# A change to a kernel

A Trainium2 kernel in Tile. Each change is traced through the code before it is run; then its result is given, and at the end why.

## The inputs

From the reference program:

~~~python
D_MODEL = 1024
BATCH = 1
SEQ = 1024
DEPTH = 1
CHUNK = 64
SUB = 16
N_SUB = CHUNK // SUB
EPS = 1e-6
A_HEADS = 8
A_DK = 128
A_KEY = A_HEADS * A_DK
A_DV = D_MODEL // A_HEADS
B_HEADS = 4
B_KEY = D_MODEL // 2
B_DK = B_KEY // B_HEADS
B_DV = D_MODEL // B_HEADS
B_RANK = 16
B_GATE_NORM = 16.0
C_HEADS = 8
C_DK = 128
C_KEY = C_HEADS * C_DK
C_DV = D_MODEL // C_HEADS
C_CONV = 4
C_QKV = 2 * C_KEY + D_MODEL
D_FF = 4 * D_MODEL
N_BRANCH = 3
SPLITS = (A_KEY, A_KEY, D_MODEL, D_MODEL,
          B_KEY, B_KEY, D_MODEL, B_RANK, D_MODEL,
          C_QKV, C_HEADS, C_HEADS, D_MODEL,
          N_BRANCH * D_MODEL)
N_IN = 2 * A_KEY + 2 * D_MODEL + 2 * B_KEY + 2 * D_MODEL + B_RANK + C_QKV + 2 * C_HEADS + D_MODEL + N_BRANCH * D_MODEL
_first_inputs = first_inputs
_narrow_inputs = first_inputs
D_MIX = D_MODEL
HEAD_DIM = 64
A_WIDTH = 3 * D_MIX // 8
A_HEADS_2 = A_WIDTH // HEAD_DIM
A_BLOCK = 128
B_WIDTH = 3 * D_MIX // 8
B_HEADS_2 = B_WIDTH // HEAD_DIM
def setup_inputs(seed=0):
    out = dict(first_inputs(seed))
    for name, value in second_inputs(seed + 1).items():
        if name != "x":
            out[name + "_2"] = value
    return out
def setup_inputs(seed=0):
    import zlib
    import numpy as np
    out = dict(_drawn_inputs(seed))
    spreads = {}
    factors = {'norm_mix_g_2': 8.0,
     'a_v_norm_g_2': 8.0,
     'a_spatial_w_2': 2.679,
     'a_spatial_b_2': 8.0,
     'b_conv_b_2': 8.0,
     'b_rg_w_2': 8.0,
     'b_rg_b_2': 64.0,
     'b_ig_w_2': 7.202,
     'b_ig_b_2': 64.0,
     'b_lambda_2': 4.785,
     'c_a_re_2': 64.0,
     'c_a_im_2': 39.048,
     'c_log_dt_2': 6.667,
     'c_b_re_2': 58.112,
     'c_b_im_2': 59.992,
     'c_c_re_2': 57.696,
     'c_c_im_2': 60.248,
     'c_glu_w_2': 7.092,
     'c_glu_b_2': 8.0,
     'mix_out_norm_g_2': 8.0,
     'norm_ffn_g_2': 8.0,
     'router_group_w_2': 4.708,
     'router_group_b_2': 8.0,
     'router_expert_w_2': 5.799,
     'router_expert_b_2': 64.0,
     'expert_w_gate_2': 4.708,
     'expert_w_up_2': 4.353,
     'expert_w_down_2': 4.366,
     'final_norm_g_2': 8.364}
    for name, (base, spread) in spreads.items():
        noise = np.random.default_rng([zlib.crc32(name.encode()), seed]).standard_normal(out[name].shape)
        drawn = base * np.exp(spread * noise) if base else spread * noise
        out[name] = jnp.asarray(drawn.astype(out[name].dtype))
    for name, factor in factors.items():
        out[name] = (out[name] * factor).astype(out[name].dtype)
    return out
~~~

## The kernel

This version passes the check below. Parts that the changes do not touch are left out, as marked.

~~~python
import math
from contextlib import ExitStack
import concourse.bass as bass
import concourse.tile as tile
from concourse import mybir
from concourse._compat import with_exitstack
import concourse._compat as _compat
def _quiet(msg, *args, **kwargs):
    pass
_compat.warn_once_per_call_stack = _quiet
_compat.log.warn_once_per_call_stack = _quiet
F32 = mybir.dt.float32
F32R = mybir.dt.float32r
I32 = mybir.dt.int32
U32 = mybir.dt.uint32
AF = mybir.ActivationFunctionType
OP = mybir.AluOpType
AX = mybir.AxisListType
PSUM = bass.MemoryType.PSUM
DRAM = bass.MemoryType.DRAM
POOL = mybir.EngineType.Pool
PE = mybir.EngineType.PE
T = 1024
D = 1024
NT = 8
EPS = 1e-6
PASSES = ((0, 0), (0, 1), (1, 0))
ORDER = [4 * g + j for j in range(4) for g in range(4)]
def bcast_rows(ap, n, parts=128):
    return bass.AP(tensor=ap.tensor, offset=ap.offset, ap=[[0, parts], [1, n]])
class Kern:
    PRI, PRC = 4000, 8000
    AHEAD = 6
# ... lines 34 to 40 stand in the diff
        s.ctx, s.tc, s.nc, s.A, s.out, s.dbg = ctx, tc, tc.nc, A, out, dbg or {}
        s.clk = 0.0
        s.cst = ctx.enter_context(tc.tile_pool(name="cst", bufs=1))
        s.dr = ctx.enter_context(tc.tile_pool(name="dr", bufs=1, space=DRAM))
        s.pp = ctx.enter_context(tc.tile_pool(name="pp", bufs=1, space=PSUM))
    def emit(s, name, ap, view=None):
# ... lines 47 to 63 left out
        return s.pp.tile([128, 512], F32, name="pl", tag="pl", bufs=2)
# ... lines 65 to 68 left out
    def consts(s):
        nc, cst = s.nc, s.cst
        with s.pool("cw") as w:
            fi = w.tile([128, 128], I32, name="fi")
            nc.gpsimd.iota(fi, pattern=[[1, 128]], base=0, channel_multiplier=0)
            pi = w.tile([128, 128], I32, name="pi")
            nc.gpsimd.iota(pi, pattern=[[0, 128]], base=0, channel_multiplier=1)
            xo = w.tile([128, 128], I32, name="xo")
            nc.vector.tensor_tensor(xo, fi, pi, op=OP.bitwise_xor)
            xf = w.tile([128, 128], F32, name="xf")
            nc.vector.tensor_copy(xf, xo)
            df = w.tile([128, 128], I32, name="df")
            nc.gpsimd.iota(df, pattern=[[1, 128]], base=0, channel_multiplier=-1)
# ... lines 82 to 92 left out
            nc.scalar.copy(s.oner, one)
# ... lines 94 to 97 left out
            for h in (1, 2, 4, 8, 16):
# ... lines 99 to 101 left out
                nc.vector.scalar_tensor_tensor(m, xf, float(2 * h), a, op0=OP.is_lt, op1=OP.mult)
# ... lines 103 to 105 left out
    def rsqrt(s, out, in_, scale, eps, n):
        nc = s.nc
        nc.vector.tensor_scalar(out, in_, scale, eps, op0=OP.mult, op1=OP.add)
        nc.gpsimd.tensor_tensor(out, out, s.mhalf[:out.shape[0], :n], op=OP.pow)
    def split(s, dst, src, n):
        s.nc.scalar.copy(dst[:, 0], src)
        s.nc.vector.tensor_sub(dst[:, 1], src, dst[:, 0].bitcast(F32))
    def piece(s, parts, k, at=None):
# ... lines 114 to 119 left out
        if at is None:
            at = s.wp, "wh", 3
        if isinstance(at, tuple):
            wp, tag, bufs = at
            w = wp.tile([128, 2, 512], F32R, name="wh", tag=tag, bufs=bufs)
        else:
            w = at
        rv = raw.rearrange("p (k n) -> p k n", k=k)[:, :, :off]
        wv = w.rearrange("p a (k n) -> p a k n", k=k)[:, :, :, :off]
        with s.tc.high_priority(s.PRI):
            s.nc.scalar.copy(wv[:, 0], rv)
            s.nc.vector.tensor_sub(wv[:, 1], rv, wv[:, 0].bitcast(F32))
        return w.rearrange("p a (k n) -> p a k n", k=k)
    def wcols(s, ap, *ranges, at=(None,) * 4):
        v = ap.rearrange("(k p) n -> p k n", p=128)
        return [s.piece([v[:, 2 * kp:2 * kp + 2, a:a + n] for a, n in ranges], 2, at[kp])
                for kp in range(4)]
    def run(s, gen):
        for _ in gen:
            pass
    def g_dense_ch(s, hT, W, evac, ths=(0, 1), ns=(0, 1)):
        acc = {}
        for kp in range(4):
            for n in ns:
                for th in ths:
# ... lines 145 to 147 left out
                    for k in range(2):
                        for i, (a, b) in enumerate(PASSES):
# ... lines 150 to 157 left out
    def g_dense_tok(s, hT, W, evac, tps=range(4)):
        acc = {}
        for kp in range(4):
            for tp in tps:
# ... lines 162 to 164 left out
                for j in range(2):
                    t = 2 * tp + j
                    for k in range(2):
                        for i, (a, b) in enumerate(PASSES):
# ... lines 169 to 188 left out
    def drive(s, blocks, queues):
        cur, state = None, [None] * len(queues)
        while True:
            best, moved = None, False
            for n, q in enumerate(queues):
                if state[n] is None:
                    if not q:
                        continue
                    state[n] = [q.pop(0), s.clk, None]
                st = state[n]
                if st[2] is not None:
                    if not st[2]():
                        continue
                    st[1:] = [max(st[1], s.clk), None]
                if st[1] > s.clk:
                    best = st[1] if best is None else min(best, st[1])
                    continue
                w = next(st[0], False)
                if w is False:
# ... lines 208 to 212 left out
            if moved:
                continue
            if cur is None:
                for i, (ok, fn) in enumerate(blocks[:s.AHEAD]):
                    if ok is None or ok():
# ... lines 218 to 220 left out
            if cur is not None:
                if next(cur, False) is False:
                    cur = None
            elif best is not None:
# ... lines 225 to 228 left out
    def to_T(s, src, dst, t4):
        nc = s.nc
        for g in range(2):
            pt = s.psl()
            for k in range(4):
                nc.tensor.transpose(pt[:, k * 128:(k + 1) * 128],
                                    src[:, (4 * g + k) * 128:(4 * g + k + 1) * 128], s.ident)
            pv = pt.rearrange("p (k t) -> p k t", k=4)
            hi = dst[:, 0, 4 * g:4 * g + 4, t4 * 128:(t4 + 1) * 128]
            nc.scalar.copy(hi, pv)
            nc.vector.tensor_sub(dst[:, 1, 4 * g:4 * g + 4, t4 * 128:(t4 + 1) * 128], pv,
                                 hi.bitcast(F32))
    def phase0(s, hT):
        nc, A = s.nc, s.A
        g = s.wk.tile([128, D], F32, name="gain0", tag="Gc", bufs=1)
        nc.scalar.dma_start(g, bcast_rows(A["ln_mix_pre"], D))
        x = A["x"][0].rearrange("(t p) d -> t p d", p=128)
        def norm(t):
            xt = (s.wc, s.wk)[t % 2].tile([128, D], F32, name="xt", tag=("wc", "ia")[t % 2], bufs=3)
            nc.sync.dma_start(xt, x[t])
            h = s.wc.tile([128, D], F32, name="h0", tag="ic", bufs=4)
            r = s.wk.tile([128, 1], F32, name="r0", tag="css", bufs=3)
            nc.scalar.activation(h, xt, AF.Square, accum_out=r)
            s.rsqrt(r, r, 1.0 / D, EPS, 1)
# ... lines 253 to 255 left out
        for t in range(NT):
            nxt = norm(t + 1) if t < NT - 1 else None
# ... lines 258 to 283 left out
    def units(s, hT, w_in, yT_d):
# ... lines 285 to 289 left out
        on = s.on
# ... lines 291 to 295 left out
        def gate(key, tag, off_g, off_m, onorm):
# ... lines 297 to 306 left out
        def first():
            free["ic"] -= 2
            free["ia"] -= 3
            P = P0
            W1 = s.wcols(w_in, (O["c_q"], 128), (O["c_k"], 128),
                         at=(V0[:, 0], V0[:, 1], (s.wk, "wa", 2), (s.wk, "wa", 2)))
# ... lines 313 to 329 left out
        for j in range(4):
            for hh in range(2):
                h = 2 * j + hh
                P = dict(h=h, j=j, hh=hh) if h else P0
# ... lines 334 to 378 left out
    def params1(s):
        nc, A, cst = s.nc, s.A, s.c1
        wk = s.wk
        rows = s.wc.tile([108, 128], F32, name="prow", tag="oc", bufs=1)
# ... lines 383 to 407 left out
        s.on = {}
# ... lines 409 to 412 left out
    def small1(s, hT, w_in, QB):
# ... lines 414 to 450 left out
        nc.scalar.activation(u, u, AF.Exp, scale=-1.0)
# ... lines 452 to 476 left out
        s.rows = s.dr.tile([2, 64, 128], F32, name="rows")
# ... lines 478 to 487 left out
    def decay_b(s):
# ... lines 489 to 493 left out
        for h in range(4):
# ... lines 495 to 497 left out
            for th in range(2):
# ... lines 499 to 501 left out
                mn.append(wk.tile([128, 512], F32, name="gmn", tag="tmp2", bufs=2))
# ... lines 503 to 527 left out
    def finish(s, y, po, cs, dv, G, gc, rho, osc, first):
# ... lines 529 to 533 left out
        nc.vector.tensor_reduce(ss[:, :n], sq[:, :n * dv].rearrange("p (c d) -> p c d", c=n),
                                axis=AX.X, op=OP.add)
# ... lines 536 to 552 left out
        if not first:
            yv = y[:, cs[0]:cs[0] + n, gc:gc + dv]
            nc.gpsimd.tensor_add(yv, yv, tmp[:, :n * dv].rearrange("p (c d) -> p c d", c=n))
    def gla(s, qkf, key, j, vc, dv, gc, osc, first, flush):
# ... lines 557 to 643 left out
        V = s.V
        S = None
        n = 512 // dv
        last = key == ("B", 3)
# ... lines 648 to 678 left out
        V = wk.tile([128, 8, 256], F32, name="V", tag="V", bufs=1)
# ... lines 680 to 728 left out
                o = wk.tile([128, 512], F32, name="yo", tag="te", bufs=s.B_TE)
# ... lines 730 to 737 left out
        nc.scalar.activation(acc, R, AF.Copy, scale=s.cw[:, 3, ci:ci + 1])
# ... lines 739 to 758 left out
    def tok_ss(s, src, keep, ss):
        nc, wk = s.nc, s.wk
        for g in range(2):
# ... lines 762 to 768 left out
            nc.vector.tensor_reduce(ss[:, 4 * g:4 * g + 4], sq.rearrange("p (c d) -> p c d", c=4),
                                    axis=AX.X, op=OP.add)
            yield s.W_T + (0.5 if keep is not None else 0.0)
    def prep_c(s, P):
# ... lines 773 to 779 left out
        be = s.wc.tile([128, 8, 128], F32, name="be", tag="be", bufs=1)
        nc.scalar.dma_start(be.rearrange("p c i -> p (c i)"), bcast_rows(s.rows[1, h * 8], T))
        E = s.wc.tile([128, 8, 128], F32, name="E", tag="E", bufs=1)
# ... lines 783 to 823 left out
    def prep_v(s, P):
        nc, wk = s.nc, s.wk
        h, v = P["h"], P["v"]
        P["B"] = B = s.wc.tile([128, 8, 128], F32, name="Bv", tag="wc", bufs=3)
# ... lines 828 to 835 left out
    def base_inverse(s):
# ... lines 837 to 840 left out
        X = s.wc.tile([128, 8, 32], F32, name="Xt", bufs=1)
# ... lines 842 to 853 left out
    def inverse(s, P):
# ... lines 855 to 859 left out
        X = s.wc.tile([128, 8, 128], F32, name="X", tag="br", bufs=1)
# ... lines 861 to 978 left out
        xt = pool.tile([128, D], F32, name="xr", tag="xr", bufs=2)
# ... lines 980 to 991 left out
    def phase2(s, yT_d, x1_d):
        nc, tc, A = s.nc, s.tc, s.A
        w = A["w_out"][0].rearrange("(k p) n -> p k n", p=128)
        yv = yT_d.rearrange("(k p) t -> p k t", p=128)
# ... lines 996 to 1025 left out
    def phase3(s, hT, x1_d, x2_d):
# ... lines 1027 to 1030 left out
        with s.pool("p3", "right") as pl, s.pool("p3a") as pa:
# ... lines 1032 to 1059 left out
            def rows(fb, nh, at=None):
                return [s.piece([dv[:, 2 * fb + k:2 * fb + k + 1, nh * 512:(nh + 1) * 512]], 1, at)
                        for k in range(2)]
            with s.pool("p3w", "right") as pw:
                at = ((pw, "wu", 8),) * 4
                s.dense_halves(hT, [expand(0, at), expand(1, at)])
            acc = pa.tile([128, 8, D], F32, name="acc")
            for fb in range(16 - s.LATE):
                if fb > 1:
                    s.dense_ch(hT, *expand(fb))
                for nh in range(2):
                    P = rows(fb, nh)
# ... lines 1072 to 1079 left out
            with s.pool("p3b") as pb:
                gp = s.gain(pb, "ln_mlp_post")
                gn = s.gain(pb, "norm_mix_g_2")
                P = [[rows(fb, nh, (pb, "wd", 4 * s.LATE - 2) if nh == 0 or fb < 15 else None)
# ... lines 1084 to 1099 left out
    def s5_tables(s, pl):
        nc, A, cst = s.nc, s.A, s.cst
        V = nc.vector
        src = pl.tile([8, 3, 2, 64], F32, name="s5src")
# ... lines 1104 to 1114 left out
        are, aim, dt = k[:, 0], k[:, 1], k[:, 2]
# ... lines 1116 to 1119 left out
        V.tensor_scalar(t, th, 0.15915494309189535, None, op0=OP.mult)
        V.tensor_scalar(t, t, 12582912.0, None, op0=OP.add)
        V.tensor_scalar(t, t, 12582912.0, None, op0=OP.subtract)
# ... lines 1123 to 1126 left out
        nc.scalar.activation(sh, th, AF.Sin, scale=0.5)
        nc.scalar.activation(em, ex, AF.Tanh, scale=0.5)
        nc.scalar.activation(t, ex, AF.Exp)
        V.scalar_tensor_tensor(em, t, 1.0, em, op0=OP.add, op1=OP.mult)
        s.r8 = cst.tile([128, 8], F32, name="r8")
        nc.scalar.activation(s.r8, ex, AF.Exp, scale=8.0)
        V.tensor_mul(c1, sh, sh)
        V.tensor_scalar(c1, c1, -2.0, None, op0=OP.mult)
        P = pl.tile([128, 2, 9, 8], F32, name="s5P")
        re1, im1 = k[:, 14], k[:, 15]
        V.scalar_tensor_tensor(re1, c1, 1.0, em, op0=OP.add, op1=OP.mult)
        V.tensor_add(re1, re1, c1)
        V.scalar_tensor_tensor(im1, em, 1.0, sn, op0=OP.add, op1=OP.mult)
# ... lines 1140 to 1161 left out
        B = pl.tile([128, 4, 8, 16], F32, name="s5B")
# ... lines 1163 to 1206 left out
        for g4 in range(4):
            ps = s.psl()
            for gi in range(4):
                g = g4 * 4 + gi
                gg, q = divmod(g, 8)
# ... lines 1212 to 1248 left out
    def phase4(s, hT, x2_d, x3_d, hn_d, next_pools):
        nc, tc, A = s.nc, s.tc, s.A
        pl = s.p4
# ... lines 1252 to 1257 left out
        def load_cols(name, n, k=1):
            t = pl.tile([128, k, n], F32, name=name.replace("_2", "p"))
            for i in range(k):
                src = A[name][0] if k == 1 else A[name][0][i]
                nc.scalar.dma_start(t[:, i], src.rearrange("(m p) -> p m", p=128))
            return t
        first = [e9("w9", F32R).rearrange("p a b c -> p (a b c)")[:, :2048]
                 .rearrange("p (n a c) -> p n a c", n=2, a=2) for _ in range(3)]
        first = [(f[:, 0], f[:, 1]) for f in first]
# ... lines 1267 to 1344 left out
        for e in range(2):
            src = A["a_spatial_b_2"][0]
# ... lines 1347 to 1411 left out
    def s5_front(s, pl, t4, e, cx):
        nc = s.nc
        V = nc.vector
# ... lines 1415 to 1420 left out
        X = e("s5X").rearrange("p a q n -> p (a q n)")[:, :2048].rearrange("p (g n) -> p g n", g=16)
        src = cxp_d.rearrange("g (q c) s n -> s c (g q) n", c=16)
# ... lines 1423 to 1452 left out
        V.tensor_tensor_scan(U[0], Rf, a, 0.0, op0=OP.mult, op1=OP.add)
        V.tensor_tensor_scan(U[1], Rf, b, 0.0, op0=OP.mult, op1=OP.add)
# ... lines 1455 to 1465 left out
        def back(dcol, glb):
# ... lines 1467 to 1473 left out
            y_d = s.dr.tile([8, 16, 16, 128], F32, name="s5y_d")
            for g4 in range(4):
                ps = s.psl()
                for gi in range(4):
                    g = g4 * 4 + gi
                    gg, q = divmod(g, 8)
                    o = ps[:, gi * 128:(gi + 1) * 128]
                    x = slice(gg * 64, gg * 64 + 64)
# ... lines 1482 to 1486 left out
                yo = pl.tile([128, 4, 128], F32, name="s5yo", tag="q2", bufs=3)
                nc.scalar.copy(yo, ps.rearrange("p (g n) -> p g n", g=4))
                nc.scalar.dma_start(y_d.rearrange("s c g n -> (s c) g n")[:, g4 * 4:g4 * 4 + 4], yo)
# ... lines 1490 to 1492 left out
            for g in range(2):
                yc = t4("s5yc")
                ycv = yc.rearrange("p (s n) -> p s n", s=8)
                for q in range(8):
                    nc.scalar.dma_start(ycv[q * 16:(q + 1) * 16],
                                        y_d.rearrange("s c g n -> g c s n")[g * 8 + q])
# ... lines 1499 to 1502 left out
                yg.append(yc)
            out = []
            for n in range(2):
                y = t4("s5out")
                yv = y.rearrange("p (n s) -> p s n", s=8)
                for th in range(2):
# ... lines 1509 to 1514 left out
                    nc.scalar.activation(tt, ps, AF.Tanh, scale=0.5, bias=glb[:, 0, n:n + 1])
                    V.scalar_tensor_tensor(yv[:, th * 4:(th + 1) * 4],
# ... lines 1517 to 1519 left out
                out.append(y)
            return out
        yield back
    def project(s, t4, e9, yA, yB, yC, x2_d, x3_d, hn_d, next_pools):
        nc, tc, A, pl = s.nc, s.tc, s.A, s.p4
        V = nc.vector
# ... lines 1526 to 1541 left out
        V.tensor_reduce(fold, s.ident.rearrange("p (j c) -> p c j", j=4)[:, :20], axis=AX.X, op=OP.add)
        lg = s.mo.tile([128, 8, 20], F32, name="lg")
        rn = pl.tile([128, 8], F32, name="rn")
        yT = [s.htile("y2T") for _ in range(2)]
        xv = x2_d.rearrange("(t p) d -> t p d", p=128)
        o1 = []
        def normed(Y, k0, scale, mul):
            acc = t4("ysq")
            for i, y in enumerate(Y):
# ... lines 1551 to 1558 left out
            r = pl.tile([128, 8], F32, name="yr", bufs=3)
            s.rsqrt(r, ps[:, :8], scale, EPS, 8)
            if mul != 1.0:
                V.tensor_scalar(r, r, mul, None, op0=OP.mult)
            for k, y in enumerate(Y, k0):
                for th in range(2):
                    x = slice(th * 512, (th + 1) * 512)
                    hi = yT[th][:, 0, k]
                    nc.scalar.activation(hi, y[:, x], AF.Copy, scale=g[:, k:k + 1])
# ... lines 1568 to 1572 left out
        def add(o, ps, r, t):
            with tc.high_priority(s.PRI):
                V.scalar_tensor_tensor(o, ps, r[:, t:t + 1], o, op0=OP.mult, op1=OP.add)
        def partial(ks, r):
            for cb in range(4):
                x = slice(cb * 256, (cb + 1) * 256)
                acc = [s.psd() for _ in range(4)]
                for kk in (ks[:2], ks[2:]):
                    if not kk:
                        continue
                    W = s.piece([w[:, kk[0]:kk[-1] + 1, x]], len(kk))
                    for t in range(8):
                        o = acc[t // 2][:, t % 2 * 256:(t % 2 + 1) * 256]
                        for n, k in enumerate(kk):
                            for i, (a, b) in enumerate(PASSES):
# ... lines 1588 to 1594 left out
        for t in range(8):
            o1.append(t4("o1"))
# ... lines 1597 to 1600 left out
        PA = [e9("pA", F32R).rearrange("p a b c -> p (a b c)")[:, :2048]
              .rearrange("p (n a c) -> p n a c", n=2, a=2) for _ in range(3)]
# ... lines 1603 to 1608 left out
        nc.scalar.dma_start(gn, bcast_rows(A["norm_ffn_g_2"], D))
        s.route_consts()
        H = {}
        def norm(t):
            with tc.high_priority(s.PRI):
                x = o1[t]
                nc.sync.dma_start(x3_d.rearrange("(t p) d -> t p d", p=128)[t], x)
# ... lines 1616 to 1618 left out
                s.rsqrt(rn[:, t:t + 1], ss, 1.0 / D, EPS, 1)
                V.scalar_tensor_tensor(h, x, rn[:, t:t + 1], gn, op0=OP.mult, op1=OP.mult)
                nc.sync.dma_start(hn_d.rearrange("(t p) d -> t p d", p=128)[t], h)
        def turn(t):
            with tc.high_priority(s.PRI):
                x, hT = o1[t], t4("hnT").rearrange("p (k t) -> p k t", k=8)
                for gg in range(2):
                    pt = s.psl()
                    for k in range(4):
                        nc.tensor.transpose(pt[:, k * 128:(k + 1) * 128],
                                            x[:, (4 * gg + k) * 128:(4 * gg + k + 1) * 128], s.ident)
                    nc.scalar.copy(hT[:, 4 * gg:4 * gg + 4], pt.rearrange("p (k t) -> p k t", k=4))
            H[t] = hT
        L = {}
        def logits(t):
            with tc.high_priority(s.PRI):
# ... lines 1635 to 1640 left out
                nc.scalar.copy(L[t], ps[:, :128])
# ... lines 1642 to 1647 left out
        def tl(name, *shape, dt=F32):
            n = math.prod(shape)
            if off[1] is None or off[0] + n > 1024:
# ... lines 1651 to 1655 left out
            if len(shape) > 1:
                k = dict(zip("abc", shape))
# ... lines 1658 to 1660 left out
        with tc.manual_schedule(engines={PE}):
            for t in range(10):
                if t < 8:
                    x = o1[t]
                    for nh in range(2):
                        ps = s.psd()
                        for k in range(3):
                            for i, (a, b) in enumerate(PASSES):
# ... lines 1669 to 1673 left out
                    if t >= 2:
                        logits_sum(t - 2)
                        if t - 2 in (s.ROUTE - 1, s.ROUTE + 1):
                            next(early)
# ... lines 1678 to 1686 left out
    def route_consts(s):
        nc, mo = s.nc, s.mo
        def iota(name, n, pattern, base, mul):
            t = mo.tile([128, n], F32, name=name)
            nc.gpsimd.iota(t, pattern=pattern, base=base, channel_multiplier=mul,
                           allow_small_or_imprecise_dtypes=True)
            return t
        s.iof = iota("iof", 128, [[1, 128]], 0, 0)
        s.tokf = iota("tokf", 16, [[1024, 2], [128, 8]], 1, 1).rearrange("p (i t) -> p i t", i=2)
        s.taken = mo.tile([128, 16], F32, name="taken")
# ... lines 1697 to 1702 stand in the diff
        n = hi - lo
        io = s.iof[:, None, :16]
        i4 = io[:, :, :4].to_broadcast([128, n, 4])
        scr = tl("rscr", n, 4)
        sc1 = tl("rsc1", n)
        def first_max(x, mx, oh):
            V.tensor_reduce(mx, x, axis=AX.X, op=OP.max)
            V.tensor_tensor(scr, x, mx[:, :, None].to_broadcast([128, n, 4]), op=OP.is_lt)
            V.scalar_tensor_tensor(scr, scr, 8.0, i4, op0=OP.mult, op1=OP.add)
            V.tensor_reduce(sc1, scr, axis=AX.X, op=OP.min)
# ... lines 1713 to 1720 left out
        V.tensor_reduce(gw, ge, axis=AX.X, op=OP.add)
# ... lines 1722 to 1727 left out
        V.tensor_reduce(es, pr.rearrange("p t (g e) -> p t e g", g=4), axis=AX.X, op=OP.add)
# ... lines 1729 to 1732 left out
        OH = [tl("OH", n, 16) for _ in range(2)]
        for oh, o in zip(OH, (o1, o2)):
# ... lines 1735 to 1748 left out
        if hi == 8:
            nc.tensor.matmul(ps[:, 128:144], s.ones, C[:, n], start=True, stop=True,
                             skip_group_check=True)
            s.cnt = s.mo.tile([128, 16], I32, name="cnt")
            V.tensor_copy(s.cnt, ps[:, 128:144])
            s.form = s.mo.tile([128, 16], I32, name="form")
# ... lines 1755 to 1763 left out
        dq = tl("dq", 2, n, dt=I32)
        df = tl("destf", 2, n)
        for i in range(2):
            V.tensor_mul(pr, OH[i], rk)
            V.tensor_reduce(df[:, i], pr, axis=AX.X, op=OP.add)
        V.tensor_copy(dq, df)
        di = tl("di", 2, 2 * n, dt=I32)
        dv = di.rearrange("p a (i t) -> p a i t", i=2)
        V.tensor_scalar(dv[:, 0], dq, 127, None, op0=OP.bitwise_and)
# ... lines 1773 to 1790 left out
        if hi == 8:
            s.slots = s.mo.tile([128, 128], I32, name="slots")
            V.tensor_scalar(s.slots, tb, -1.0, None, op0=OP.add)
        p = tl("rp", n)
        V.tensor_sub(p, m2, m1)
        nc.scalar.activation(p, p, AF.Exp)
        V.tensor_scalar(m1, p, 1.0, None, op0=OP.add)
        V.reciprocal(m1, m1)
        V.tensor_mul(s.gate[:, 0, lo:hi], m1, gw)
        V.tensor_mul(s.gate[:, 1, lo:hi], s.gate[:, 0, lo:hi], p)
        V.tensor_reduce(p, M.rearrange("p t (g e) -> p t e g", g=4)[:, :, 3], axis=AX.X, op=OP.add)
# ... lines 1802 to 1813 stand in the diff
        for kind, q, *i in list(s.at)[len(P):n]:
            late = len(P) % sum(s.B_RW) >= s.B_RW[0]
            i = i[0] if i else 0
            k = 4 if kind == "w" and i < 4 else 2
# ... lines 1818 to 1826 stand in the diff
                      for w in ("expert_w_gate_2", "expert_w_up_2")]
            elif kind == "w":
                vs = [rows("expert_w_down_2", ORDER[q])[:, 2 * i - 8:2 * i - 6]]
            n1 = t.shape[-1] // max(len(vs), 1)
            for j, v in enumerate(vs):
                if after is not None:
                    s.nc.vector.tensor_copy(t[:, 0, j * n1:j * n1 + 1], after[:, 0:1])
                s.nc.sync.dma_start(t[..., j * n1:(j + 1) * n1], v)
            P.append(t)
    def part(s, *k):
        return s.parts[s.at[k]]
    def weight(s, q, i):
        if i < 16:
            return s.part("w", q, i // 4)[:, i % 4]
        k, nh = divmod(i - 16, 2)
        return s.part("w", q, 4 + k // 2)[:, k % 2, nh * 512:(nh + 1) * 512]
    def moe(s, hn_d, x3_d, y_d):
# ... lines 1844 to 1857 stand in the diff
                nc.scalar.activation(junk, x, AF.Square, accum_out=rs)
                s.rsqrt(rs, rs, 1.0 / D, EPS, 1)
            def put(x, idx):
                d = nc.gpsimd.indirect_dma_start(
                    out=s.out, out_offset=bass.IndirectOffsetOnAxis(ap=idx, axis=0), in_=x,
                    in_offset=None, bounds_check=T - 1, oob_is_err=False)
# ... lines 1864 to 1879 stand in the diff
                    out=x, out_offset=None, in_=hn_d, in_offset=bass.IndirectOffsetOnAxis(
                        ap=(ifull if full else ia)[:n, o:o + 1], axis=0),
                    **({} if full else dict(bounds_check=T - 1, oob_is_err=False)))
            def gather(e, b, tag, bufs):
                x = pl.tile([128, D], F32, name="xg", tag=tag, bufs=bufs)
                fetch(e, b, x, True)
                return x
            def turn(x, xT):
                for g in range(2):
# ... lines 1889 to 1894 left out
                    nc.scalar.copy(hi, pv)
                    V.tensor_sub(xT[:, 1, 4 * g:4 * g + 4], pv, hi.bitcast(F32))
            def turn_half(x, xT, p):
                pt = s.psl()
                for k in range(8):
                    nc.tensor.transpose(pt[:, k * 64:(k + 1) * 64], x[p:p + 64, k * 128:(k + 1) * 128],
                                        s.ident[p:p + 64, p:p + 64])
                pv = pt.rearrange("p (k t) -> p k t", k=8)
                nc.scalar.copy(xT[:, :, :64], pv)
                V.tensor_sub(xT[:, :, 64:], pv, xT[:, :, :64].bitcast(F32))
            def cut(q, i):
# ... lines 1906 to 1945 stand in the diff
                        h = pl.tile([128, 10, 64], F32R, name="ehH", tag="ehH", bufs=1)
                        nc.scalar.copy(h[:, 4::5], s.ident.rearrange("p (a t) -> p a t", a=2))
                    else:
                        h = pl.tile([128, 2, 4, 128], F32R, name="ehT", tag="ehT", bufs=2)
                    B.append((xT, b, half, h, []))
                def bank(half, w):
                    return s.psd() if alone or not half else (s.pss, s.pst)[w]()
                def piece(i):
                    return ring[i % s.B_PC]
                def done(i):
# ... lines 1956 to 1958 left out
                    elif nxt is not None:
                        cut(nxt, n - 24)
                    for f in steps.get(i, ()):
                        f()
                def gate_up(blk, fh, k):
                    xT, _, half, _, P = blk
                    w = piece(8 * fh + k)
                    if len(P) == fh:
                        P.append(bank(half, fh))
                    if half:
# ... lines 1969 to 1971 left out
                    else:
                        for i, (a, c) in enumerate(PASSES):
                            nc.tensor.matmul(P[fh], xT[:, a, k], w[:, c], start=(k == 0 and i == 0),
                                             stop=(k == 7 and i == 2))
                def unit(blk, fh):
                    _, _, half, hT, P = blk
                    with tc.high_priority(s.PRI):
                        g, u = P[fh][:, :256], P[fh][:, 256:]
                        if half:
                            t = pl.tile([128, 512], F32, name="th", tag="yoh", bufs=1)
                            nc.scalar.copy(t[:, :256], g)
                            V.tensor_copy(t[:, 256:], u)
                        else:
                            t = pl.tile([128, 256], F32, name="et", tag="et", bufs=3)
                            nc.scalar.activation(t, g, AF.Tanh, scale=0.5)
                            V.scalar_tensor_tensor(t, t, 1.0, g, op0=OP.add, op1=OP.mult)
                            V.scalar_tensor_tensor(t, t, 0.5, u, op0=OP.mult, op1=OP.mult)
                    def turned():
# ... lines 1990 to 1994 left out
                        if half:
# ... lines 1996 to 2000 left out
                            nc.scalar.activation(y, g, AF.Tanh, scale=0.5)
# ... lines 2002 to 2004 left out
                        hi, lo = [hT[:, 5 * fh + i:5 * fh + i + 3:2] if half else hT[:, i, 2 * fh:2 * fh + 2]
                                  for i in range(2)]
                        nc.scalar.copy(hi, pv)
# ... lines 2008 to 2012 left out
                for blk in B:
                    for k in range(s.LEAD):
                        gate_up(blk, 0, k)
                        if blk is B[-1]:
                            done(k)
                turns = []
                for i in range(s.LEAD, 16):
                    if i == 8:
                        turns = [unit(blk, 0) for blk in B[::-1]]
                    for blk in B:
# ... lines 2023 to 2026 left out
                turns = [unit(blk, 1) for blk in B[::-1]]
                tail()
                Q = [[] for _ in B]
                def down(j, k, nh):
                    _, _, half, hT, _ = B[j]
                    if len(Q[j]) == nh:
                        Q[j].append(bank(half, nh))
                    w = piece(16 + 2 * k + nh)
                    for i, (a, c) in enumerate(PASSES):
                        r = 2 * k + k // 2 + a
                        h = hT[:, r:r + 2].rearrange("p a t -> p (a t)") if half else hT[:, a, k]
                        nc.tensor.matmul(Q[j][nh], h, w[:, c], start=(k == 0 and i == 0),
                                         stop=(k == 3 and i == 2))
                for n, (k, nh) in enumerate(((0, 0), (1, 0), (0, 1), (1, 1), (2, 0), (2, 1), (3, 0), (3, 1))):
                    for j in range(len(B)):
                        down(j, k, nh)
# ... lines 2043 to 2072 stand in the diff
            X = [X[0] + [pl.tile([128, D], F32, name=f"xg1{i}"), xg2] for i in range(2)]
            def fetch_all(q):
                e, xs = ORDER[q], X[q % 2]
                form[q] = nc.values_load(s.form[0:1, e:e + 1], min_val=0, max_val=4)
                c = cnt[q] = nc.values_load(s.cnt[0:1, e:e + 1], min_val=0, max_val=1024)
                fetch(e, 0, xs[0], q < 2)
                for i in tc.Switch({POOL: form[q]}, 5) if q >= 2 else (0,):
# ... lines 2080 to 2088 left out
                turn(X[q % 2][0], XT)
            nop = lambda: None
            with tc.manual_schedule(engines={POOL, PE}):
                fetch_all(0)
                s.load(sum(s.B_RW), X[0][0])
                ready(0)
# ... lines 2095 to 2101 stand in the diff
                        fetch_all(q + 1)
                    c = cnt[q]
                    e = ORDER[q]
                    b0 = (XT, 0, False, nop)
                    b1 = (XT1, 1, False, lambda: turn(X[q % 2][1], XT1))
                    def later(b, last):
                        xs = [gather(e, b + i, "yo2", 2) for i in range(2)]
                        body(q, [(XT, b, False, lambda: turn(xs[0], XT)),
                                 (XT1, b + 1, False, lambda: turn(xs[1], XT1))],
                             nxt if last else q, tail if last else nop)
# ... lines 2112 to 2118 left out
                    def run(*specs):
                        return lambda: body(q, specs, nxt, tail)
                    def half(xT, i):
                        return xT, i, True, lambda: turn_half(X[q % 2][i], xT, 64 * (q % 2) if i == 2 else 0)
                    forms = (many, run(b0, b1, half(XT2, 2)), run(b0, b1), run(b0, half(XTH, 1)), run(b0))
                    for i in tc.Switch(form[q], 5):
                        forms[i]()
# ... lines 2126 to 2135 stand in the diff
            s.wp = ds.enter_context(s.pool("wp"))
            s.hp = ds.enter_context(s.pool("hp"))
            yT_d = s.phase1()
            s.second(ds, yT_d, x1_d, x2_d, x3_d, hn_d, y_d)
    def second(s, ds, yT_d, x1_d, x2_d, x3_d, hn_d, y_d):
        with ExitStack() as es:
            s.mo = es.enter_context(s.pool("mo", "right"))
# ... lines 2143 to 2153 stand in the diff
                s.load(s.EARLY)
            with s.pool("p4e", "right") as s.p4e, s.pool("p4", "right") as s.p4:
                s.phase4(hT, x2_d, x3_d, hn_d, next_pools)
            s.rw.append(es.enter_context(s.pool("rwb")))
            s.moe(hn_d, x3_d, y_d)
_INS = [
# ... lines 2160 to 2168 left out
def kernel(**inputs):
# ... lines 2170 to 2174 left out
    for name in _INS:
        a = _np.ascontiguousarray(inputs[name])
        arrays[f"in_{name}_dram"] = a
        args[name] = nc.dram_tensor(f"in_{name}_dram", a.shape, mybir.dt.from_np(a.dtype),
                                    kind="ExternalInput").ap()
    out = nc.dram_tensor("out_0_dram", (1, T, D), F32, kind="ExternalOutput").ap()
# ... lines 2181 to 2185 left out
~~~

## The check

Each version is built for the chip and then run in the instruction-level simulator with its race detector on. The run must end, and the outputs must be finite and agree with the reference within bounds. A version can fail by a data race, a semaphore race, a deadlock, NaN or inf, wrong values, a read of memory that it has not written, or a refusal by the build. The simulator fills memory that was never written with NaN and refuses most reads of bytes that still belong to an earlier tile. Tile gives a tile its slot at its first write; tiles of one tag take their slots in the order in which the code first writes them, while other ready work may be reordered; a deadlock over slots is found when the kernel is built.

## Change 1, to the kernel above

~~~diff
--- before.py
+++ after.py
@@ -34,7 +34,7 @@
     W_Q0, W_LV, W_S, W_FI, W_T, W_H, W_BI = 2.79, 2.35, 1.0, 4.5, 1.69, 1.6, 40.0
     W_FL, W_PC, W_R, W_FB, W_F0, W_D = 15.6, 16.93, 1.0, 21.76, 20.0, 5.0
     B_RAW, B_TE, LATE, B_RW, ROUTE, EARLY = 2, 2, 2, (10, 4), 4, 6
-    F_G, F_A, F_T = 5, 15, ((2, 8, 14), (10, 16, 22))
+    F_G, F_T, TILES = 5, (4, 7, 11), (0, 1, 2, 1)
     T_A, T_B, LEAD = 10, 2, 4
     POOLCUT, B_PC = (10, 13, 19, 22), 6
     def __init__(s, ctx, tc, A, out, dbg):
@@ -1697,6 +1697,9 @@
         nc.vector.memset(s.taken, 0.0)
         s.gate = mo.tile([128, 2, 8], F32, name="gate")
         s.rest = mo.tile([128, 8], I32, name="rest")
+        s.dump = mo.tile([128, 128], I32, name="dump")
+        nc.gpsimd.iota(s.dump.rearrange("p (e b) -> p e b", b=8), pattern=[[0, 16], [128, 8]], base=1,
+                       channel_multiplier=1)
     def route(s, lg, lo, hi, tl):
         nc, tc = s.nc, s.tc
         V = nc.vector
@@ -1802,12 +1805,8 @@
         V.scalar_tensor_tensor(p, p, 1024.0, s.tokf[:, 0, lo:hi], op0=OP.mult, op1=OP.add)
         V.tensor_scalar(s.rest[:, lo:hi], p, -1.0, None, op0=OP.add)
         if hi == 8:
-            gg = s.mo.tile([128, 2, 8, 2], F32, name="gg")
-            for i in range(2):
-                V.tensor_copy(gg[:, i, :, 0], s.gate[:, i])
-                V.tensor_copy(gg[:, i, :, 1], s.gate[:, 1 - i])
-            nc.sync.dma_start(s.gate_d.rearrange("(i t p) c -> p (i t) c", p=128, i=2),
-                              gg.rearrange("p i t c -> p (i t) c"))
+            nc.sync.dma_start(s.gate_d.rearrange("(i t p) c -> p (i t c)", p=128, i=2),
+                              s.gate.rearrange("p i t -> p (i t)"))
     def load(s, n, after=None):
         A, P = s.A, s.parts
         rows = lambda name, e: A[name][0][e].rearrange("(k p) n -> p k n", p=128)
@@ -1818,9 +1817,7 @@
             t = s.rw[late].tile([128, k, 2048 // k], F32, name="part", tag="rw", bufs=s.B_RW[late])
             vs = []
             if kind == "x":
-                vs = [s.x3v[:, 2 * q - 24:2 * q - 22]]
-            elif kind == "y":
-                vs = [s.yv[:, q::8]]
+                vs = [s.x3v[:, 2 * q:2 * q + 2]]
             elif kind == "w" and i < 4:
                 f, r = divmod(i, 2)
                 vs = [rows(w, ORDER[q])[:, 4 * r:4 * r + 4, f * 256:(f + 1) * 256]
@@ -1844,14 +1841,14 @@
         nc, tc, A = s.nc, s.tc, s.A
         V = nc.vector
         with s.pool("me") as pl:
-            ia, ir = pl.tile([128, 128], I32, name="ia"), s.slots
+            ia, ir = [pl.tile([128, 128], I32, name=n) for n in ("ia", "ir")]
             ifull = pl.tile([128, 128], I32, name="ifull")
-            last = s.slots.rearrange("p (g e b) -> p g e b", g=4, e=4)[:, :, 3]
-            own, oth = [pl.tile([128, 4, 8], I32, name=n) for n in ("own", "oth")]
-            V.tensor_single_scalar(own, last, 2 * T - 1, op=OP.bitwise_and)
-            V.tensor_single_scalar(oth, own, T, op=OP.bitwise_xor)
-            for v, m in ((ifull, T - 1), (ia, 3 * T - 1), (ir, 4 * T - 1)):
+            own = pl.tile([128, 128], I32, name="own")
+            for v, m in ((ifull, T - 1), (ia, 3 * T - 1), (own, 2 * T - 1)):
                 V.tensor_single_scalar(v, s.slots, m, op=OP.bitwise_and)
+            V.tensor_single_scalar(ir, s.slots, 0, op=OP.is_lt)
+            V.tensor_tensor(ir, ir, s.dump, op=OP.mult)
+            V.tensor_tensor(ir, ir, ifull, op=OP.add)
             gf = pl.tile([128, D], F32, name="gf")
             nc.scalar.dma_start(gf, bcast_rows(A["final_norm_g_2"], D))
             def ss_rms(rs, x, junk):
@@ -1864,16 +1861,13 @@
                 tc.add_to_no_dep_group("out", d.ins)
                 tc.declare_no_dep(d.ins, group="out", reason="rows of the output are disjoint")
             def rest(t):
-                x, y = s.part("x", 12 + t // 2)[:, t % 2], s.part("y", t)
-                rs = []
-                def add():
-                    for i in range(2):
-                        V.scalar_tensor_tensor(x, y[:, i], s.gate[:, i, t:t + 1], x, op0=OP.mult, op1=OP.add)
-                def scale():
-                    rs.append(pl.tile([128, 1], F32, name="rs", tag="rs", bufs=4))
-                    ss_rms(rs[0], x, y[:, 0])
-                    V.scalar_tensor_tensor(x, x, rs[0], gf, op0=OP.mult, op1=OP.mult)
-                return add, scale, lambda: put(x, s.rest[:, t:t + 1])
+                x = s.part("x", t // 2)[:, t % 2]
+                rs = pl.tile([128, 1], F32, name="rs", tag="rs", bufs=4)
+                def sums():
+                    junk = pl.tile([128, D], F32, name="junk", tag="yo2", bufs=2)
+                    ss_rms(rs, x, junk)
+                return (sums, lambda: V.scalar_tensor_tensor(x, x, rs, gf, op0=OP.mult, op1=OP.mult),
+                        lambda: put(x, s.rest[:, t:t + 1]))
             def fetch(e, b, x, full=False):
                 n, o = x.shape[0], 8 * e + b
                 nc.gpsimd.indirect_dma_start(
@@ -1906,40 +1900,29 @@
                 x, w = s.weight(q, i), ring[i % s.B_PC]
                 nc.scalar.copy(w[:, 0], x)
                 (nc.gpsimd if i in s.POOLCUT else V).tensor_sub(w[:, 1], x, w[:, 0].bitcast(F32))
-            def others(q, specs):
-                E, adds = [], []
+            def get(q, specs):
                 for j, (_, b, half, _) in enumerate(specs):
-                    if j == 2:
-                        for add in adds:
-                            add()
-                        adds = []
                     m = 64 if half else 128
-                    o, c = ORDER[q] * 8 + b, ORDER[q] // 4
-                    y = pl.tile([m, D], F32, name="yr", tag="yo2", bufs=2)
-                    g = pl.tile([128, 2], F32, name="gr", tag="gr", bufs=3)
-                    x = s.part("f", q)[:m, j] if j < 2 else pl.tile([m, D], F32, name="xr", tag="yo2", bufs=2)
-                    for d, src, i in ((x, x3_d, ifull[:m, o:o + 1]), (g[:m], s.gate_d, own[:m, c, b:b + 1]),
-                                      (y, y_d, oth[:m, c, b:b + 1])):
+                    o, x = ORDER[q] * 8 + b, None
+                    g = pl.tile([m, 1], F32, name="gr", tag="gr", bufs=3)
+                    loads = [(g, s.gate_d, own)]
+                    if q >= 12:
+                        x = s.part("f", q)[:m, j] if j < 2 else pl.tile([m, D], F32, name="xr", tag="yoh", bufs=1)
+                        loads.append((x, x3_d, ifull))
+                    for d, src, i in loads:
                         nc.gpsimd.indirect_dma_start(
                             out=d, out_offset=None, in_=src,
-                            in_offset=bass.IndirectOffsetOnAxis(ap=i, axis=0))
-                    E.append((x, g))
-                    adds.append(lambda x=x, y=y, g=g, m=m: V.scalar_tensor_tensor(
-                        x, y, g[:m, 1:2], x, op0=OP.mult, op1=OP.add))
-                return E, adds
+                            in_offset=bass.IndirectOffsetOnAxis(ap=i[:m, o:o + 1], axis=0))
+                    yield x, g
             def body(q, specs, nxt, tail):
                 alone = len(specs) == 1
                 B, E, steps = [], [], {}
-                if q >= 12:
-                    def get():
-                        e, adds = others(q, specs)
-                        E.extend(e)
-                        steps.setdefault(s.F_A, []).extend(adds)
-                    steps = {s.F_G: [get]}
-                    if nxt != q:
-                        for j, at in enumerate(s.F_T):
-                            for f, n in zip(rest(2 * q - 24 + j), at):
-                                steps.setdefault(n, []).append(f)
+                steps = {s.F_G: [lambda: E.extend(get(q, specs))]}
+                if q >= 12 and nxt != q:
+                    n = sum(s.TILES[:q - 12])
+                    for t in range(2 * n, 2 * n + 2 * s.TILES[q - 12]):
+                        for f, at in zip(rest(t), s.F_T):
+                            steps.setdefault(at + 3 * (t - 2 * n), []).append(f)
                 for xT, b, half, prep in specs:
                     prep()
                     if half:
@@ -2043,30 +2026,26 @@
                     done(16 + 2 * k + nh)
                     if n >= (s.T_B if alone else 1) and turns:
                         turns.pop(0)()
-                if E:
-                    for (_, b, half, _, _), p, (x, g) in zip(B, Q, E):
-                        m = 64 if half else 128
-                        for j in range(2):
-                            xh = x[:, j * 512:(j + 1) * 512]
-                            V.scalar_tensor_tensor(xh, p[j][:m], g[:m, 0:1], xh, op0=OP.mult, op1=OP.add)
-                        rs = pl.tile([128, 1], F32, name="rs", tag="rs", bufs=4)[:m]
-                        junk = pl.tile([m, D], F32, name="junk", tag="yo2", bufs=2)
-                        ss_rms(rs, x, junk)
-                        V.scalar_tensor_tensor(x, x, rs, gf[:m], op0=OP.mult, op1=OP.mult)
-                        o = ORDER[q] * 8 + b
-                        put(x, ia[:m, o:o + 1])
-                    return
-                for (_, b, half, _, _), p in zip(B, Q):
+                for (_, b, half, _, _), p, (x, g) in zip(B, Q, E):
                     m = 64 if half else 128
-                    yo = pl.tile([m, D], F32, name="yo", tag="yoh" if half else "yo2", bufs=1 if half else 2)
-                    nc.scalar.copy(yo[:, :512], p[0][:m])
-                    V.tensor_copy(yo[:, 512:], p[1][:m])
                     o = ORDER[q] * 8 + b
-                    d = nc.gpsimd.indirect_dma_start(
-                        out=y_d, out_offset=bass.IndirectOffsetOnAxis(ap=ir[:m, o:o + 1], axis=0),
-                        in_=yo, in_offset=None, bounds_check=2 * T - 1, oob_is_err=False)
-                    tc.add_to_no_dep_group("y", d.ins)
-                    tc.declare_no_dep(d.ins, group="y", reason="rows of y_d are disjoint")
+                    if x is None:
+                        yo = pl.tile([m, D], F32, name="yo", tag="yoh" if half else "yo2", bufs=1 if half else 2)
+                        nc.scalar.activation(yo[:, :512], p[0][:m], AF.Copy, scale=g)
+                        V.tensor_scalar(yo[:, 512:], p[1][:m], g, None, op0=OP.mult)
+                        d = nc.gpsimd.indirect_dma_start(
+                            out=y_d, out_offset=bass.IndirectOffsetOnAxis(ap=ir[:m, o:o + 1], axis=0),
+                            in_=yo, in_offset=None, compute_op=OP.add, bounds_check=2 * T - 1)
+                        tc.add_to_no_dep_group(f"y{q}", d.ins)
+                        tc.declare_no_dep(d.ins, group=f"y{q}", reason="rows of an expert are disjoint")
+                        continue
+                    for j in range(2):
+                        xh = x[:, j * 512:(j + 1) * 512]
+                        V.scalar_tensor_tensor(xh, p[j][:m], g, xh, op0=OP.mult, op1=OP.add)
+                    rs = pl.tile([m, 1], F32, name="rs", tag="rs", bufs=4)
+                    ss_rms(rs, x, pl.tile([m, D], F32, name="junk", tag="yo2", bufs=2))
+                    V.scalar_tensor_tensor(x, x, rs, gf[:m], op0=OP.mult, op1=OP.mult)
+                    put(x, ia[:m, o:o + 1])
             cnt, form = {}, {}
             X = [[pl.tile([128, D], F32, name="xg0")] for _ in range(1)] * 2
             xg2 = pl.tile([128, D], F32, name="xg2")
@@ -2095,7 +2074,7 @@
                 for i in range(s.B_PC):
                     cut(0, i)
                 for q in range(16):
-                    s.load(s.at["w", q, 0] + sum(s.B_RW))
+                    s.load(s.first[q] + sum(s.B_RW))
                     nxt = None if q == 15 else q + 1
                     tail = nop if q == 15 else (lambda: ready(q + 1))
                     if q < 15:
@@ -2126,10 +2105,10 @@
     def main(s):
         nc, tc = s.nc, s.tc
         dt = lambda n, *sh: s.dr.tile(list(sh), F32, name=n)
-        x3_d, hn_d = (dt(n, T, D) for n in ("x3_d", "hn_d"))
+        x1_d, hn_d = (dt(n, T, D) for n in ("x1_d", "hn_d"))
         y_d = dt("y_d", 2 * T, D)
-        x1_d, x2_d = y_d[:T], y_d[T:]
-        s.gate_d = dt("gate_d", 2 * T, 2)
+        x3_d, x2_d = y_d[:T], y_d[T:]
+        s.gate_d = dt("gate_d", 2 * T, 1)
         with ExitStack() as ds:
             s.c1 = ds.enter_context(s.pool("c1"))
             s.consts()
@@ -2143,11 +2122,13 @@
             hT = s.phase2(yT_d, x1_d)
             hT = s.phase3(hT, x1_d, x2_d)
             s.parts, s.rw, s.at = [], [], {}
+            s.first, tiles = [], iter(range(4))
             for q in range(16):
-                for k in [("w", q, i) for i in range(6)] + ([] if q < 12 else [
-                        ("f", q), ("x", q), ("y", 2 * q - 24), ("y", 2 * q - 23)]):
+                s.first.append(len(s.at))
+                for k in ([("x", next(tiles)) for _ in range(s.TILES[q - 12])] if q >= 12 else []) + [
+                        ("w", q, i) for i in range(6)] + ([("f", q)] if q >= 12 else []):
                     s.at[k] = len(s.at)
-            s.x3v, s.yv = (v.rearrange("(n p) d -> p n d", p=128) for v in (x3_d, y_d))
+            s.x3v = x3_d.rearrange("(n p) d -> p n d", p=128)
             def next_pools():
                 ds.close()
                 s.rw.append(es.enter_context(s.pool("rwa")))
~~~

### Trace

1. The hunks in order.
 - Constants: `F_A` goes, `F_T = (4, 7, 11)`, `TILES = (0, 1, 2, 1)`.
 - `route_consts`: a new `s.dump`, [128,128] int32, filled by iota.
 - `route`: `gate_d` is written with one column, straight from `s.gate`.
 - `load`: the "y" parts go, and "x" parts read `x3v[:, 2*q:2*q+2]`.
 - `moe` head: `ir`, `ifull`, `ia` and `own` are new full tiles, built from `s.slots` and `s.dump`.
 - `rest`: normalises and puts an "x" part, with `junk` on tag `yo2`.
 - `others` becomes `get`: a gate gather for every q, an x gather for q >= 12, the third x on tag `yoh` with one buffer.
 - The end of `body`: an accumulating scatter for q < 12, the final sum for q >= 12.
 - Load counts, the DRAM tiles (`x3_d` is now `y_d[:T]`), the part table and `s.first`.

2. `s.dump` over (e, b): base 1 + p + 128*b, so b=0, p=0 gives 1, b=3, p=5 gives 390, b=7, p=127 gives 1024. `ifull` for an empty slot, -1 & 1023, is 1023. So `ir` runs from 1024 to 2047 for empty slots, and is the token for others. Can one DMA name a row twice? Each empty slot of one expert has its own (p, b), and each token appears once per expert. The maximum 2047 equals `bounds_check=2*T-1`. The Trainium skill's DMA page warns of repeated destination indices in one accumulating DMA; here there are none. The dump rows lie in `x2_d`, whose contents are no longer needed in `moe`.

3. Who writes `gate_d` and `s.dump`? The iota in `route_consts` precedes `moe`, and the gate DMA sits in `if hi == 8`. Row `i*1024 + t*128 + p` receives `gate[p, i, t]`, and `own = slots & 2047` selects i and the token. Shapes match: [128,16] on both sides. An empty slot reads row 2047, which is written.

4. Operands of the scatter branch: `nc.scalar.activation(... AF.Copy, scale=g)` and `tensor_scalar(..., p[1][:m], g, ...)` take a [m,1] pointer operand in SBUF and PSUM data, both open to ScalarE and VectorE. The accumulating DMA is issued from GpSimd, the engine that the skill's DMA page requires for it. Groups are `f"y{q}"`, so only DMAs of one expert are exempt from order, and their rows are disjoint. Those of different experts keep the tracked order.

5. When are "x" parts read? Entries before q=12: 12*6 = 72. q=12 adds 7 (six w, one f), so `first[13]` is 79 and `("x", 0)` has index 79. At q=11, `s.load(s.first[11] + 14)` is `load(80)`, which takes indices below 80. Thus `x3v[:, 0:2]`, rows 0 to 255, is loaded before the body of q=11 is written. Is anything added to those rows later? `ORDER[11]` is expert 14, and its scatter adds to `y_d` token rows after that load. The dependency tracker keeps code order, so the add waits for the load, and the part lacks expert 14's share. For q=13's `rest(0)` and `rest(1)` that gives finite but incomplete sums for tokens that use expert 14 without expert 15. Indices 87 and 88 load at q=13 (79+14=93; `load(86)` at q=12 stops at 85), after q=11. So only the first part is early. This is a wrong-value fault, met at run time.

6. Tag `yoh`, one buffer, in the form `run(b0, b1, half(XT2, 2))` with q >= 12. The third spec has j=2 and half=True, so `x` is `pl.tile([m, D], F32, name="xr", tag="yoh", bufs=1)`, m=64. When is it first written? `steps = {s.F_G: [lambda: E.extend(get(q, specs))]}` with `F_G` 5, and `done` runs `for f in steps.get(i, ()): f()`. The first four calls, k = 0 to 3, come in the LEAD loop; `done(5)` falls in the loop over i from 4 to 15. `extend` exhausts the generator, so the x3 gather into `xr` is written at i=5.

7. Who else uses that slot while `xr` lives? At i=8, `turns = [unit(blk, 0) for blk in B[::-1]]`. For the half block, `unit` writes `t = pl.tile([128, 512], F32, name="th", tag="yoh", bufs=1)` followed by `nc.scalar.copy(t[:, :256], g)`. That copy sits in the body of `unit`, not in `turned`, so its place is after the gather. `th` therefore follows `xr` in the one slot and must wait for the release of `xr`.

8. When is `xr` released? Its last accessors are at the end of `body`: `V.scalar_tensor_tensor(xh, p[j][:m], g, xh, ...)`, the norm and `put(x, ...)`. There `p` is `Q[2]`, filled by `down`, whose stationary operand is `hT` of the half block. `turned` and its y lines produce `hT` from the `th` values; part of those lines is left out, but the half path's `g` and `u` leave PSUM only through `t` in the printed branch. So `xr` waits for `down`, `down` for `hT`, `hT` for `th`, and `th` for the slot of `xr`. The cycle does not depend on the data.

9. Could order save it? One tag's tiles are first written in code order, so `th` cannot take the slot ahead of `xr`. PE instructions are under `manual_schedule`, so matmuls also keep code order. Could the branch be absent? `for i in tc.Switch(form[q], 5): forms[i]()` traces all five forms for every q, so the three-block form is built for q=12 onward whatever the routing. In the removed code this tile had tag `yo2` with two buffers, apart from `th`. For q < 12 there is no such cycle: `x` is None and `yo` on `yoh` is first written after the half block's `down` matmuls.

10. Remaining places, briefly. `g` uses tag `gr` with three buffers and at most three specs, so all are live together without reuse. `rs` of `rest` has four buffers. The two-block half form has j=1 and uses part "f", so it has no `yoh` gather.

11. Two faults stand: the early load of rows 0 to 255, which would yield finite wrong sums at run time, and the `yoh` cycle, certain on every schedule and found when the kernel is built. The build comes first, so the forecast is a deadlock over the `yoh` slot in the three-block form at q=12.

Verdict before the run: it deadlocks (chance of passing: 3 in 100).

### Result

The version deadlocked.

~~~text
DeadlockException: Deadlock detected!
Tile th_60852 (needed by I-60853, InstTensorCopy from kernel.py::1965) is waiting for a slot of tag 'yoh' of pool 'me' (bufs=1); all of that tag's slots are held by xr_60825.
If the tiles on a line above must be live at the same time, raise bufs= for their tag or give some of them another tag.
  line 2162, in kernel: with tile.TileContext(nc, schedule_with_timeline_sim=True) as tc:
~~~

## Trying a fix

Steps 6 to 9 found it: `th_60852`, needed by I-60853 at line 1965, waits for the one `yoh` slot that `xr_60825` holds. `xr` moves to `yo2`. Step 5's early load is mended too, by listing "x" parts after the "w" parts.

~~~diff
--- before.py
+++ after.py
@@ -1908,5 +1908,5 @@
                     loads = [(g, s.gate_d, own)]
                     if q >= 12:
-                        x = s.part("f", q)[:m, j] if j < 2 else pl.tile([m, D], F32, name="xr", tag="yoh", bufs=1)
+                        x = s.part("f", q)[:m, j] if j < 2 else pl.tile([m, D], F32, name="xr", tag="yo2", bufs=2)
                         loads.append((x, x3_d, ifull))
                     for d, src, i in loads:
@@ -2126,6 +2126,6 @@
             for q in range(16):
                 s.first.append(len(s.at))
-                for k in ([("x", next(tiles)) for _ in range(s.TILES[q - 12])] if q >= 12 else []) + [
-                        ("w", q, i) for i in range(6)] + ([("f", q)] if q >= 12 else []):
+                for k in [("w", q, i) for i in range(6)] + ([] if q < 12 else [
+                        ("x", next(tiles)) for _ in range(s.TILES[q - 12])] + [("f", q)]):
                     s.at[k] = len(s.at)
             s.x3v = x3_d.rearrange("(n p) d -> p n d", p=128)
~~~

One `xr` holds one `yo2` slot while each short-lived `junk` uses the other, so `th` no longer waits on it. `("x", 0)` becomes index 85, which `load(80)` at q=11 leaves out and `load(86)` at q=12 takes, after every accumulating scatter. No bytes are added, and each window of 14 parts still fits 10 and 4 buffers. The main risk is an unseen fault in the accumulating scatters or left-out lines. Chance of passing: 77 in 100.

The patched version passed the check.

The pass confirms the patched build and its simulated run, though not on a chip. The patch cures the slot cycle. While `xr` lives, every `junk` tile must share the other `yo2` slot. The reordering of the parts cures the early read by the code's order: `load(80)` at q=11 stops before index 85. No run tested that hunk alone, so it is not proven.

## Why change 1 failed

The rule comes from the code and the message: when a tag has one buffer, a slot held by a tile whose last use depends on a later tile of that tag can never be handed on. Before the change `xr` was on `yo2` with two buffers, apart from `th`.

The second fault's rule comes from the order of the code: a prefetch written before an accumulating scatter to the same rows reads the sum without it, because the tracker makes the add wait for the load. Before the change the token rows of `x3_d` lay apart from `y_d`, and no scatter added to them.

On a chip. The build stops while the instructions are being ordered, so no program exists and nothing reaches a chip.

The trace in hindsight. The forecast was right. Steps 6 to 9 decided it: gather at 5, `th` at 8, one slot, release only after `down`. Step 1 errs on a detail: only `ir` and `own` are new full tiles, while `ia` and `ifull` were full tiles before the change. Step 6 leans on left-out lines of `done`, step 8 on left-out lines of `turned`; the result confirms the pair and the slot.

Step 5's second fault was never run: the build stopped first, and the patched version no longer has it. Its count holds: 66 + 14 = 80 reaches index 79, `("x", 0)`, before expert 14's scatter in q=11. The doubts on dump rows, `gate_d` and the pointer operands closed in steps 2 to 4 concern lines that stand in the patched version too, which the check accepted.

To carry over. When a tile moves to another tag, list that tag's other tiles first written during its life. Where its last use depends on any of them, check that the tag's remaining buffers can hold them, in every traced form of a switch; with one buffer none remains. When loads run ahead by a count, check that no later write still puts into the rows that they read a value that their user needs.
